# A change to a kernel

A Trainium2 kernel in raw Bass. Each change is traced through the code before it is run; then its result is given, and at the end why.

## The inputs

From the reference program:

~~~python
D_MODEL = 2048
BATCH = 1
SEQ = 256
DEPTH = 1
DEC_BATCH = 8
DEC_SEQ = 8
PAST_LEN = 2048
PAGE_SIZE = 128
CONV_W = D_MODEL // 4
NSA_W = D_MODEL // 2
MLSTM_W = D_MODEL // 4
MIX_W = CONV_W + NSA_W + MLSTM_W
CONV_K = 3
HEAD_DIM = 64
NSA_HEADS = NSA_W // HEAD_DIM
NSA_KV_HEADS = 4
NSA_GROUP = NSA_HEADS // NSA_KV_HEADS
CMP_STRIDE = 16
CMP_BLOCK = 2 * CMP_STRIDE
SEL_BLOCK = 64
SEL_TOPN = 16
WINDOW = 512
SEL_QBLOCK = 64
WIN_QBLOCK = 128
MLSTM_HEADS = 4
MLSTM_DH = MLSTM_W // MLSTM_HEADS
MLSTM_CHUNK = 64
PEER_HEADS = 8
PEER_NKEYS = 128
PEER_EXPERTS = PEER_NKEYS * PEER_NKEYS
PEER_DKEY = 256
PEER_TOPK = 16
PEER_TBLOCK = 128
RMS_EPS = 1e-6
MASK_BIG = 1e9
SPLIT_SIZES = (CONV_W, CONV_W, CONV_W, NSA_W, 6 * NSA_KV_HEADS * HEAD_DIM, 3 * NSA_HEADS,
               MLSTM_W, MLSTM_W, MLSTM_W, MLSTM_W, MLSTM_HEADS, MLSTM_HEADS)
IN_COLS = sum(SPLIT_SIZES)
kernel_name = 'hymba_conv_nsa_mlstm_peer_step'
~~~

The reference program's inputs, by name, type and shape:

~~~text
x_prompt: float32 [1, 256, 2048]
x_sample: float32 [8, 8, 2048]
cache_nsa_kv: float32 [1, 160, 128, 4, 4, 64]
state_win_kv: float32 [1, 8, 512, 2, 4, 64]
state_conv: float32 [1, 8, 2, 512]
state_mlstm_C: float32 [1, 8, 4, 128, 128]
state_mlstm_n: float32 [1, 8, 4, 128]
state_mlstm_m: float32 [1, 8, 4]
page_table: int32 [8, 16]
norm1_g: float32 [1, 2048]
w_in: float32 [1, 2048, 6200]
conv_w: float32 [1, 3, 512]
mlstm_gate_b: float32 [1, 2, 4]
mlstm_norm_g: float32 [1, 512]
w_out: float32 [1, 2048, 2048]
norm2_g: float32 [1, 2048]
peer_wq: float32 [1, 2048, 2048]
peer_subkeys: float32 [1, 8, 2, 128, 128]
peer_u: float32 [1, 16384, 2048]
peer_v: float32 [1, 16384, 2048]
final_norm_g: float32 [2048]
~~~

## The kernel

This version passes the check below. Parts that the changes do not touch are left out, as marked.

~~~python
from contextlib import ExitStack
import numpy as np
import concourse.bass as bass
from concourse import mybir
F32 = mybir.dt.float32
I32 = mybir.dt.int32
BF16 = mybir.dt.bfloat16
U32 = mybir.dt.uint32
ALU = mybir.AluOpType
ACT = mybir.ActivationFunctionType
AX = mybir.AxisListType.X
P = 128
D = 2048
SEQ, DEC_B, DEC_S = 256, 8, 8
PAST, PAGE = 2048, 128
NPAGE = PAST // PAGE
CONV_W, NSA_W, ML_W = 512, 1024, 512
HD, KVH, GRP = 64, 4, 4
HEADS = KVH * GRP
WIN = 512
MH, DH = 4, 128
PH, NKEY, TOPK = 8, 128, 16
EPS = 1e-6
NEG = -1e30
BIG = 1e9
GELU_C = 2.0 * (2.0 / np.pi) ** 0.5
GELU_K = 0.044715
CB, CC, CH = 0, 512, 1024
ZQ = 1536
ZKV = 2560
ZG = 4096
ZMQ, ZMK, ZMV, ZMO = 4144, 4656, 5168, 5680
ZMI, ZMF = 6192, 6196
ZC = 6200
TILES = 3
ROWS = [128, 128, 64]
KT = D // P
TOK = SEQ + DEC_B * DEC_S
WC = 512
NFULL = ZC // WC
TAIL = ZC - NFULL * WC
NSLOT = 4
KS = KT // NSLOT
W_LOADS = 4 * (NFULL + 8)
NBUF = 4
# ... lines 46 to 84 left out
    def __init__(self, eng):
        self.eng, self.n, self.i, self.per, self.base = eng, {}, None, {}, {}
    def value(self, sem):
        if self.i is not None and sem in self.per:
            return self.i * self.per[sem] + (self.base.get(sem, 0) + self.n.get(sem, 0))
        return self.n.get(sem, 0)
    def sig(self, ins, sem, amount=1):
        assert self.i is None or sem in self.per, "a semaphore without a count for this loop"
        self.n[sem] = self.n.get(sem, 0) + amount
        ins.then_inc(sem, amount)
    def own(self, ins, sem):
        self.sig(ins, sem)
        self.eng.wait_ge(sem, self.value(sem))
    def enter(self, i, per):
        self.i, self.per = i, per
        self.base = {s: self.n.get(s, 0) for s in per}
        for s in per:
            self.n[s] = 0
    def leave(self, count):
        for s, k in self.per.items():
            assert self.n[s] == k, ("per iteration", self.n[s], "stated", k)
            self.n[s] = self.base[s] + count * k
        self.i, self.per = None, {}
def bc(ap, shape):
    return ap.to_broadcast(shape)
def hybrid_step(nc, at, ncol, const, x_prompt, x_sample, cache_nsa_kv, state_win_kv, state_conv, state_mlstm_C,
# ... lines 111 to 115 left out
    with ExitStack() as ctx:
        def sem(name):
            return ctx.enter_context(nc.semaphore(name))
        CONST = 0
        SMALL = CONST + ncol
        R_BUF = SMALL + 1500
        R_H = R_BUF + NBUF * D
        R_ACC = R_H + 2 * D
        R_PROD = R_ACC + D
        R_X = R_PROD + D // 2
        R_XT = R_X + D
        R_Y = R_XT + D
        R_SKT = R_Y + D
        R_RING = R_SKT + D
        R_Z = R_RING + NSLOT * KS * WC
        R_TEMP = R_Z + 2 * ZC
        ARENA = 53200
        arena = ctx.enter_context(nc.sbuf_tensor("arena", [P, ARENA], F32))
        def mem(start, cols):
            assert start + cols <= ARENA
            return arena[:, start:start + cols]
        def mem3(start, a, b):
            return mem(start, a * b).rearrange("p (a b) -> p a b", a=a)
        KONST = mem(CONST, ncol)
        X, XT, Y = mem(R_X, D), mem3(R_XT, KT, P), mem(R_Y, D)
        QP = mem3(R_Y, 16, P)
        RING = mem(R_RING, NSLOT * KS * WC).rearrange("p (s k n) -> p s k n", s=NSLOT, k=KS)
        TAILW = mem3(R_RING, KT, TAIL)
        Z = [mem(R_Z, ZC), mem(R_Z + ZC, ZC), mem(R_Z, ZC)]
        G2B = [z[:, 0:D] for z in Z]
        SKT = mem3(R_SKT, 16, P)
        SK = mem3(R_Z + ZC, 16, P)
        BUF = mem3(R_BUF, NBUF, D)
        H = [mem(R_H, D), mem(R_H + D, D), mem(R_H, D)]
        ACC = mem(R_ACC, D)
        PROD = mem(R_PROD, D // 2).bitcast(BF16)
        PP = mem(R_RING, 2048).rearrange("p (u g n) -> p u g n", u=2, g=4)
        PPT = mem3(R_RING + 2048, 2, 512)
        PCM, PCT = mem(R_RING + 3072, 256), mem(R_RING + 3328, 256)
        VBD = mem3(R_RING + 3584, 2, 512)
        KC = mem3(R_RING + 4608, 2, 16)
        OTMP = mem(R_RING + 4640, 256)
        CREP = mem3(R_RING + 4896, 2, 128)
        CW = [mem3(R_RING + 5152, 3, 512)] * 2 + [mem3(R_Z + ZC + 3072, 3, 512)]
        QT, KTS, KTW = mem3(R_TEMP, 8, P), mem3(R_TEMP + 1024, 2, SEQ), mem3(R_TEMP + 1536, 2, SEQ)
        MQT = mem3(R_TEMP + 2048, MH, P)
        MKT = mem3(R_TEMP + 2560, MH, SEQ)
        MD, MW, MWT, DG = (mem(R_TEMP + 3584 + 256 * n, 256) for n in range(4))
        KW = mem3(R_TEMP + 4608, 2, DH)
        HN = mem(R_TEMP + 4864, DH)
        CP = mem(R_TEMP + 4992, DH)
        N32 = mem(R_TEMP + 5120, DH)
        ZERO2 = mem(R_TEMP + 5248, 512)
        PAGES = [mem(R_Z + ZC + 1024 * g, 1024) for g in range(6)] + [mem(R_RING + 1024 * g, 1024) for g in range(8)] \
            + [mem(R_XT + 1024 * g, 1024) for g in range(2)]
        WINP = [Z[2][:, ZQ + 512 * w:ZQ + 512 * w + 512] for w in range(2)] + [mem(R_X + 512 * w, 512) for w in range(2)]
        QTS = mem3(R_X + 1024, 8, 64)
        KTN = mem(R_X + 1536, 256).rearrange("p (b i n) -> p b i n", b=2, i=2)
        OROW = mem3(R_X + 1792, 3, 64)
        SS, SW, PC = mem(R_TEMP, 2056), mem(R_TEMP + 2056, 520), mem(R_TEMP + 2576, 128)
        KTG, PTB = mem3(R_TEMP + 2704, 2, 512), mem3(R_TEMP + 3728, 2, 512)
        CK, CV = mem3(R_TEMP + 4752, 2, 128), mem(R_TEMP + 5008, 256)
        QB, VN = mem3(R_TEMP + 5264, 2, 128), mem3(R_TEMP + 5520, 2, 256)
        assert R_TEMP + 6032 <= ARENA
        OS = mem3(R_TEMP, 3, 1024)
        MC, VB, QCM = (mem3(R_Z + ZC + 1024 * n, DEC_B, DH) for n in range(3))
        SC, SCW = mem3(R_RING, 16, P), mem3(R_RING + D, 16, P)
        CAND, CANDW = mem3(R_RING + 2 * D, PH, 256), mem3(R_RING + 3 * D, PH, 256)
        OH = mem(R_XT, D)
        TV, TIF = mem3(R_Y, 16, TOPK), mem3(R_Y + 256, 16, TOPK)
        TI = mem3(R_Y + 512, 16, TOPK).bitcast(U32)
        CVAL, FHI, FLO, E1, E2 = (mem3(R_Y + 768 + 128 * n, PH, TOPK) for n in range(5))
        CPOS, CHI, CLO = (mem3(R_Y + 1408 + 128 * n, PH, TOPK).bitcast(U32) for n in range(3))
        GSUM = mem(R_Y + 1792, PH)
        X2, GFB = mem3(R_Z, TILES, D), mem(R_RING, D)
        JUNK = [mem(R_Y, D), mem(R_RING + D, D)]
        def k_(name):
            a, b = at[name]
            return KONST[:, a:b]
        small_at = [SMALL]
        def small(cols):
            a = small_at[0]
            small_at[0] += cols
            assert small_at[0] <= R_BUF, small_at[0] - SMALL
            return arena[:, a:a + cols]
        def small3(a, b):
            return small(a * b).rearrange("p (a b) -> p a b", a=a)
        G1T, G2T, GB = small(KT), small(KT), small(8)
        ss, rstd = small(4), small(4)
        WAITED = small(1)
        GATE = small(48)
        PT_ROW = small(128).bitcast(I32)
# ... lines 208 to 213 left out
        DECD, DECB = small3(MH, DEC_B), small3(MH, DEC_B)
        NT, NO = small(32), small(36)
        EIDX, GG = small3(2, 128).bitcast(I32), small3(2, 128)
        CUR = small3(2, TOPK).bitcast(I32)
        DOTS, GE1, GE2, WV = small(TOPK), small(TOPK), small(TOPK), small(TOPK)
        WCELL = small(34)
        ps = ctx.enter_context(nc.psum_tensor("ps", [P, 8, 512], F32))
        ld_const, ld_x, ld_small, ld_pt = sem("ld_const"), sem("x_in"), sem("ld_small"), sem("ld_page_table")
        v_own, a_own, a_xn, v_set = sem("vector_step_done"), sem("x_ss"), sem("x_scaled"), sem("places_set")
        v_rstd1, t_x, v_xt = sem("rstd1_ready"), sem("x_transposed"), sem("xt_stored")
        w_slot = [sem("w_slot%d_in" % s) for s in range(NSLOT)]
        w_used, w_tail = sem("w_slot_used"), sem("w_tail_in")
# ... lines 226 to 238 left out
        t_us, v_um, a_ue, t_ut, a_ut, t_uv, v_uy = (sem("unit_scores_done"), sem("unit_masked"), sem("unit_exp_done"),
                                                    sem("unit_transposed"), sem("unit_t_stored"), sem("unit_values_done"), sem("unit_y_ready"))
        v_u, st_u, ld_u, ld_cw, v_y = sem("conv_u_ready"), sem("conv_u_stored"), sem("shifted_u_in"), sem("conv_w_in"), sem("y_ready")
# ... lines 242 to 248 left out
        t_no, v_no, a_sig, v_ssq, a_ssq, ld_g = sem("n_transposed"), sem("n_ready"), sem("out_gate_exp"), sem("head_ss_ready"), sem("head_rms_ready"), sem("mlstm_g_in")
        t_y, a_yt, v_x1, ld_xr, a_ss2, v_ss2, a_h, t_h, a_ht = (
            sem("y_transposed"), sem("yt_stored"), sem("x1_ready"), sem("x_again_in"), sem("x1_ss"), sem("x1_rstd"), sem("h_scaled"),
            sem("h_transposed"), sem("ht_stored"))
        ld_g2, ld_gf, ld_sk, t_sk, v_sk, t_qp, a_qp, t_sc, a_sc = (
            sem("norm2_g_in"), sem("final_g_in"), sem("subkeys_in"), sem("subkeys_transposed"), sem("subkeys_t_stored"), sem("peer_q_done"),
            sem("peer_q_stored"), sem("key_scores_done"), sem("key_scores_stored"))
        v_cd, a_cd, v_route, v_acc0 = sem("candidates_shifted"), sem("gates_exp"), sem("routes_ready"), sem("peer_sum_starts")
# ... lines 257 to 259 left out
        v_x2, st_x2, ld_x2, a_ss3, v_ss3, v_out = sem("x2_ready"), sem("x2_stored"), sem("x2_in"), sem("x2_ss"), sem("x2_rstd"), sem("y_out_ready")
        block = ctx.enter_context(nc.Block())
        SCALE = HD ** -0.5
        YB = CONV_W
        YM = CONV_W + NSA_W
        UNITS = [(br, kv) for br in (1, 2) for kv in range(KVH)]
        NU = len(UNITS)
        UT0 = [0, NU]
        rows = lambda t: slice(0, ROWS[t])
        TURNS = [PH, PH, PH // 2]
        GELU_CHUNKS = [[], [2, 6, 10], []]
        AT_NSA = [None, 3, 0]
        AT_ROWS, AT_STATE, AT_OUT, AT_WQ = [None, 5, 4], [None, None, 5], [None, 6, 6], [None, 7, 7]
        def w_part(w, c, part):
            return w[0].rearrange("(k p) n -> p k n", p=P)[:, KS * part:KS * part + KS, bass.ts(c, WC)]
# ... lines 275 to 280 left out
                def selected_keys(g):
                    for hp in range(2):
                        for q in range(4):
                            last = nc.tensor.transpose(ps[:, (2, 4)[g % 2] + hp, q * 128:q * 128 + 128],
                                                       PAGES[4 * g + q][:, 512 + hp * 128:640 + hp * 128], ident)
                    last.then_inc(t_kt, 1)
# ... lines 287 to 388 left out
            def unit_scores(n):
                br, kv = UNITS[n]
                hp, e = kv // 2, kv % 2
                w = (t + 1) * P
                keys = (KTS, KTW)[br - 1]
                if n >= 2:
                    pe.wait_ge(v_um, NU * t + n - 1)
                for g in range(GRP):
                    out = ps[:, 2 * (n % 2) + g // 2, (g % 2) * 256:(g % 2) * 256 + w]
                    last = nc.tensor.matmul(out, QT[64 * e:64 * e + 64, hp * 4 + g, :], keys[64 * e:64 * e + 64, hp, 0:w], start=True, stop=True)
                last.then_inc(t_us, 1)
# ... lines 400 to 419 left out
        def _(sp):
# ... lines 421 to 425 left out
            for t in range(TILES):
                r = rows(t)
                W0 = W_LOADS * t
                if t:
                    sp.wait_ge(v_acc0, t)
                sp.dma_start(X[r], x_rows[t]).then_inc(ld_x, 16)
                if t == 0:
                    with nc.allow_non_contiguous_dma(reason="vectors laid along partitions"):
                        sp.dma_start(G1T, norm1_g[0].rearrange("(k p) -> p k", p=P)).then_inc(ld_small, 16)
                        sp.dma_start(G2T, norm2_g[0].rearrange("(k p) -> p k", p=P)).then_inc(ld_small, 16)
                for s in range(NSLOT):
                    sp.dma_start(RING[:, s], w_part(w_in, 0, s)).then_inc(w_slot[s], 16)
                with sp.Fori(1, NFULL) as i:
                    for s in range(NSLOT):
                        sp.wait_ge(w_used, i * NSLOT + (W0 + s - 3))
                        sp.dma_start(RING[:, s], w_part(w_in, i, s)).then_inc(w_slot[s], 16)
                sp.wait_ge(w_used, W0 + 4 * NFULL - 3)
                sp.dma_start(TAILW, w_in[0].rearrange("(k p) n -> p k n", p=P)[:, :, NFULL * WC:]).then_inc(w_tail, 16)
# ... lines 444 to 457 left out
                    def pages(b, part, done):
                        for g in range(NPAGE):
                            page = sp.value_load(PT_ROW[0:1, bass.ds(b * NPAGE + g, 1)], min_val=0, max_val=159)
                            sp.dma_start(PAGES[g][:, part], cache_nsa_kv[0].rearrange("g p a h d -> g p (a h d)")[bass.ds(page, 1)]
                                         .rearrange("g p n -> (g p) n")[:, part]).then_inc(done, 16)
                    def window(b):
                        for w in range(4):
                            sp.dma_start(WINP[w], state_win_kv[0].rearrange("b (w p) a h d -> b w p (a h d)", p=P)[bass.ds(b, 1), w]
                                         .rearrange("b p n -> (b p) n")).then_inc(win_in, 16)
                    def values(b):
                        sp.wait_ge(t_pv, b * 7 + 7)
                        for n in range(2):
                            sp.dma_start(VN[0:8, n, :], new_kv.rearrange("(b s) n -> b s n", s=8)[bass.ds(b, 1), :, 768 + 512 * n:1024 + 512 * n]
                                         .rearrange("b s n -> (b s) n")).then_inc(vnew_in, 16)
                        pages(b, slice(768, 1024), pv_in)
                    def branches(b):
                        sp.wait_ge(v_or, b + 2)
                        for n in range(3):
                            sp.dma_start(branch_out[n].rearrange("b q h d -> b h q d")[bass.ds(b, 1)].rearrange("b h q d -> (b h) q d"),
                                         OROW[:, n, :]).then_inc(st_or, 16)
# ... lines 478 to 507 left out
                else:
# ... lines 509 to 511 left out
                    sp.dma_start(s_conv[0], ext[:, 8:10]).then_inc(st_out, 16)
                    for j, o in ((0, ZQ + 512), (1, CH)):
                        sp.dma_start(Z[t][r, o:o + 512], ext[:, j:j + 8]).then_inc(ld_u, 16)
                if t == 1:
                    for h in range(MH):
                        sp.wait_ge(v_c, h + 1)
                        sp.dma_start(p_C[0, 0, h], CP).then_inc(st_c, 16)
# ... lines 519 to 521 left out
                if t == 2:
# ... lines 523 to 536 left out
                    for b in range(DEC_B):
                        sp.dma_start(s_m[0, b:b + 1], MNEW[8 * b:8 * b + 1, 2]).then_inc(st_out, 16)
                sp.wait_ge(v_y, t + 1)
                sp.dma_start(X[r], x_rows[t]).then_inc(ld_xr, 16)
                sp.dma_start(G2B[t], norm2_g.to_broadcast([P, D])).then_inc(ld_g2, 16)
                for w, n0 in ((w_out, 4 * NFULL), (peer_wq, 4 * NFULL + 16)):
                    for n in range(16):
                        if n or w is peer_wq:
                            sp.wait_ge(w_used, W0 + n0 + n - 3)
                        sp.dma_start(RING[:, n % 4], w_part(w, n // 4, n % 4)).then_inc(w_slot[n % 4], 16)
                if t == 2:
                    sp.dma_start(s_win[0].rearrange("b w a h d -> b w (a h d)")[:, 0:WIN - 8],
# ... lines 549 to 566 left out
        def _(pe):
            ident, ones, comp = k_("ident"), k_("ones"), k_("compress")
            pe.wait_ge(ld_const, 16)
            def transposed(t, src, done):
                r = ROWS[t]
                for j in range(4):
                    for q in range(4):
                        k = 4 * j + q
                        last = nc.tensor.transpose(ps[:, j, q * P:q * P + r], src[0:r, k * P:(k + 1) * P], ident[0:r, 0:r])
                    last.then_inc(done, 1)
            for t in range(TILES):
# ... lines 578 to 605 left out
                def mlstm_qk():
                    for n, o in ((0, ZMQ), (1, ZMK)):
                        for h in range(MH):
                            last = nc.tensor.transpose(ps[:, 3 + 2 * n, h * P:h * P + r], z[0:r, o + h * P:o + h * P + P], ident[0:r, 0:r])
                        last.then_inc(t_mt, 1)
# ... lines 611 to 658 left out
                if t:
# ... lines 660 to 684 left out
                    pe.wait_ge(v_no, t)
                pe.wait_ge(v_y, t + 1)
                pe.wait_ge(v_hn, MH * t + MH)
                transposed(t, Y, t_y)
                pe.wait_ge(a_yt, 4 * t + 4)
                for c in range(4):
                    for s in range(NSLOT):
                        pe.wait_ge(w_slot[s], 16 * ((W_LOADS // 4) * t + NFULL + c + 1))
                        for j in range(KS):
                            k = KS * s + j
                            last = nc.tensor.matmul(ps[0:r, 4 + c, :], XT[:, k, 0:r], RING[:, s, j, :], start=(k == 0), stop=(k == KT - 1))
                        last.then_inc(w_used, 1)
                if t == 0:
                    pe.wait_ge(ld_sk, 16)
# ... lines 699 to 702 left out
                    pe.wait_ge(v_sk, 4)
                pe.wait_ge(a_h, t + 1)
                transposed(t, H[t], t_h)
                pe.wait_ge(a_ht, 16 * t + 16)
                pe.wait_ge(v_x1, 4 * t + 4)
                for c in range(4):
                    if c >= 2:
                        pe.wait_ge(a_qp, 16 * t + 4 * c - 4)
                    for s in range(NSLOT):
                        pe.wait_ge(w_slot[s], 16 * ((W_LOADS // 4) * t + NFULL + 4 + c + 1))
                        for j in range(4):
                            for k in range(KS):
                                last = nc.tensor.matmul(ps[:, 4 * (c % 2) + j, 0:r], RING[:, s, k, j * P:j * P + P], XT[:, KS * s + k, 0:r],
                                                        start=(s == 0 and k == 0), stop=(s == 3 and k == KS - 1))
                        last.then_inc(w_used, 1)
                pe.wait_ge(a_qp, 16 * t + 16)
                for j in range(4):
                    for q in range(4):
# ... lines 721 to 723 left out
        def _(act):
            act.sem_inc(a_z, 4)
            def gelu_exp(i):
                act.wait_ge(v_ge, i + 1)
                nc.scalar.activation(GE1, GE1, ACT.Exp, scale=-GELU_C).then_inc(a_ge, 1)
            for t in range(TILES):
                m, r, z = ROWS[t], rows(t), Z[t]
                W0 = W_LOADS * t
                act.wait_ge(ld_x, 16 * t + 16)
                nc.scalar.activation(Y[r], X[r], ACT.Square, accum_out=ss[r, 0:1]).then_inc(a_own, 1)
                act.wait_ge(v_rstd1, 2 * t + 1)
                nc.scalar.activation(rstd[r, 0:1], ss[r, 0:1], ACT.Sqrt).then_inc(a_own, 1)
                act.wait_ge(v_rstd1, 2 * t + 2)
                nc.scalar.activation(X[r], X[r], ACT.Copy, scale=rstd[r, 0:1]).then_inc(a_xn, 1)
                if t == 2:
                    act.wait_ge(st_out, 16 * 7)
# ... lines 740 to 749 left out
                def mlstm_qk():
                    for bank, out in ((3, MQT[:, :, 0:m]), (5, MKT[:, :, P * (t % 2):P * (t % 2) + m])):
                        act.wait_ge(t_mt, 2 * t + 1 + bank // 5)
                        nc.scalar.copy(out, ps[:, bank].rearrange("p (h n) -> p h n", h=MH)[:, :, 0:m]).then_inc(a_mt, 1)
                if t < 2:
# ... lines 755 to 757 left out
                    def unit_exp(n):
                        act.wait_ge(v_um, NU * t + n + 1)
                        for g in range(GRP):
                            row = PP[:, n % 2, g, 0:(t + 1) * P]
                            nc.scalar.activation(row, row, ACT.Exp, bias=pmx[:, n % 2, g:g + 1], scale=SCALE,
                                                 accum_out=psm[:, n % 2, g:g + 1]).then_inc(a_ue, 1)
                    unit_exp(0)
                    for n in range(NU):
                        if n + 1 < NU:
                            unit_exp(n + 1)
                        act.wait_ge(t_uv, NU * t + n) if NU * t + n else None
                        for kt in range(t + 1):
                            act.wait_ge(t_ut, UT0[t] + (t + 1) * n + kt + 1)
                            nc.scalar.copy(PPT[:, kt], ps[:, 4 + kt, :]).then_inc(a_ut, 1)
                        if t and n % 4 == 1:
                            gelu_exp(AT_NSA[1] + n // 4)
                else:
                    with act.Fori(0, DEC_B // 2) as bb:
                        for x in range(2):
                            def at_batch(per, more):
                                return bb * (2 * per) + (x * per + more)
# ... lines 779 to 783 left out
                            def keys(g):
                                act.wait_ge(t_kt, at_batch(5, g + 1))
                                if g == 2:
                                    act.wait_ge(t_wins, at_batch(1, 1))
                                elif g > 2:
                                    act.wait_ge(t_sel, at_batch(4, g - 2))
                                bank = (4, 2)[g % 2]
                                nc.scalar.copy((KTG, PTB)[g % 2], ps[:, bank:bank + 2, :]).then_inc(a_kt, 1)
                            def probs(n):
                                act.wait_ge(t_pt, at_batch(7, n + 1))
                                act.wait_ge(t_pv, at_batch(7, n + 6))
                                if n == 0:
                                    nc.scalar.copy(PTB[:, 0, 0:128], ps[:, 4, 0:128]).then_inc(a_pt, 1)
                                elif n == 2:
                                    nc.scalar.copy(PTB[0:8, 0, 0:256], ps[0:8, 4, 0:256]).then_inc(a_pt, 1)
                                else:
                                    nc.scalar.copy(PTB[:, n % 2, :], ps[:, 4 + n % 2, :]).then_inc(a_pt, 1)
# ... lines 801 to 853 left out
                for k in range(KT):
                    if k % 4 == 0:
                        act.wait_ge(t_h, 4 * t + k // 4 + 1)
                    nc.scalar.activation(XT[:, k, 0:m], ps[:, k // 4, (k % 4) * P:(k % 4) * P + m], ACT.Copy, scale=G2T[:, k:k + 1]).then_inc(a_ht, 1)
                for c in range(4):
                    act.wait_ge(w_used, W0 + 4 * NFULL + 16 + 4 * c + 4)
                    for j in range(4):
                        nc.scalar.copy(QP[:, 4 * c + j, 0:m], ps[:, 4 * (c % 2) + j, 0:m]).then_inc(a_qp, 1)
                    if AT_WQ[t] is not None and c == 1:
                        gelu_exp(PH * (t - 1) + AT_WQ[t])
                for j in range(4):
                    act.wait_ge(t_sc, 4 * t + j + 1)
                    nc.scalar.copy(SC[r, 4 * j:4 * j + 4], ps[r, j].rearrange("p (q n) -> p q n", q=4)).then_inc(a_sc, 1)
                act.wait_ge(v_cd, t + 1)
                nc.scalar.activation(GG[r, t % 2], GG[r, t % 2], ACT.Exp).then_inc(a_cd, 1)
            def final_norm(t):
                x2 = X2[:, t] if t < 2 else ACC
                nc.scalar.activation(JUNK[t % 2][rows(t)], x2[rows(t)], ACT.Square, accum_out=ss[rows(t), t:t + 1]).then_inc(a_ss3, 1)
                act.wait_ge(v_ss3, t + 1)
                nc.scalar.activation(rstd[rows(t), t:t + 1], ss[rows(t), t:t + 1], ACT.Sqrt).then_inc(a_ss3, 1)
            act.wait_ge(v_acc0, TILES)
            act.wait_ge(ld_x2, 32)
            final_norm(0)
            final_norm(1)
# ... lines 878 to 882 left out
        def _(dve):
            cnt = Counts(dve)
            PER_BATCH, PER_GATE = 34, 6
            def own(ins, plain=False):
                cnt.own(ins, v_own)
                if plain:
                    nc.vector.memset(WAITED, 0.0)
            def expert_steps(i, t, first, last):
                r = slice(0, P)
                for n in range(first, last):
                    dve.wait_ge(g_in[n % NBUF], i * 128 + (16 * (n // NBUF) + 16))
                    if n < 16:
                        nc.vector.tensor_tensor_reduce(out=PROD[r], in0=BUF[r, n % NBUF], in1=H[t][r], scale=1.0, scalar=0.0, op0=ALU.mult,
                                                       op1=ALU.add, accum_out=DOTS[r, n:n + 1]).then_inc(g_used, 1)
                    else:
                        nc.vector.scalar_tensor_tensor(out=ACC[r], in0=BUF[r, n % NBUF], scalar=WV[r, n - 16:n - 15], in1=ACC[r],
                                                       op0=ALU.mult, op1=ALU.add).then_inc(g_used, 1)
                    dve.wait_ge(g_used, i * 32 + (n + NBUF + 1))
            def expert_weights(i, t, h):
                r = slice(0, P)
                own(nc.vector.tensor_tensor(GE1[r], DOTS[r], DOTS[r], ALU.mult))
                own(nc.vector.tensor_scalar(GE1[r], GE1[r], GELU_K, 1.0, ALU.mult, ALU.add))
                nc.vector.tensor_tensor(GE1[r], GE1[r], DOTS[r], ALU.mult).then_inc(v_ge, 1)
                dve.wait_ge(a_ge, i + 1)
                own(nc.vector.tensor_scalar(GE2[r], GE1[r], 1.0, None, ALU.add))
                own(nc.vector.reciprocal(GE2[r], GE2[r]))
                own(nc.vector.tensor_tensor(GE2[r], GE2[r], DOTS[r], ALU.mult))
                own(nc.vector.tensor_tensor(WV[r], GE2[r], GG[r, t % 2, bass.ds(h * TOPK, TOPK)], ALU.mult))
            def interleaved(t, h, quarter):
                i = PH * (t - 1) + h
                expert_steps(i, t - 1, 8 * quarter, 8 * quarter + 8)
                if quarter == 1:
                    expert_weights(i, t - 1, h)
            def expert_loop(t, first, last):
                with dve.Fori(first, last) as h:
                    cnt.enter(h - first, {v_own: PER_GATE})
                    expert_steps(h + PH * t, t, 0, 16)
                    expert_weights(h + PH * t, t, h)
                    expert_steps(h + PH * t, t, 16, 32)
                    cnt.leave(last - first)
            def best(r, vals, idx, src, work, n):
                for first in (True, False):
                    k = slice(0, 8) if first else slice(8, 16)
                    for i in range(n):
                        ins = nc.vector.max(vals[r, i, k], (src if first else work)[r, i])
                    own(ins)
                    for i in range(n):
                        ins = nc.vector.max_index(idx[r, i, k], vals[r, i, k], (src if first else work)[r, i])
                        if first:
                            ins = nc.vector.match_replace(work[r, i], vals[r, i, k], src[r, i], NEG)
                    own(ins)
            dve.wait_ge(ld_const, 16)
            own(nc.vector.memset(GE1, 0.0))
            own(nc.vector.memset(NO, 0.0))
            own(nc.vector.memset(ZERO2, 0.0))
            dve.sem_inc(g_used, NBUF)
            for t in range(TILES):
                m, r, z = ROWS[t], rows(t), Z[t]
                W0 = W_LOADS * t
                dve.wait_ge(a_own, 2 * t + 1)
                nc.vector.tensor_scalar(ss[r, 0:1], ss[r, 0:1], 1.0 / D, EPS, ALU.mult, ALU.add).then_inc(v_rstd1, 1)
                dve.wait_ge(a_own, 2 * t + 2)
                nc.vector.reciprocal(rstd[r, 0:1], rstd[r, 0:1]).then_inc(v_rstd1, 1)
                dve.wait_ge(ld_small, 48)
                for j in range(4):
                    dve.wait_ge(t_x, 4 * t + j + 1)
# ... lines 949 to 969 left out
                if t < 2:
                    for u in range(t + 1):
                        nc.vector.tensor_copy(CREP[:, u].rearrange("p (h c) -> p h c", c=16),
                                              bc(k_("compress")[:, 120 - 8 * u:136 - 8 * u].unsqueeze(1), [P, 8, 16])).then_inc(v_crep, 1)
                    dve.wait_ge(a_z, 13 * t + 17)
                    dve.sem_inc(v_u, 1)
                    nc.vector.tensor_tensor(z[r, CC:CC + 512], z[r, CC:CC + 512], z[r, CH:CH + 512], ALU.mult).then_inc(v_u, 1)
                    dve.wait_ge(t_pc, t + 1)
                    nc.vector.tensor_copy(KC.rearrange("p a b -> p (a b)"), ps[:, 5, 0:32]).then_inc(v_pck, 1)
# ... lines 979 to 1005 left out
                    def unit_mask(n):
                        if n >= 2:
                            dve.wait_ge(t_ut, UT0[t] + (t + 1) * (n - 1))
                        dve.wait_ge(t_us, NU * t + n + 1)
                        src = ps[:, 2 * (n % 2):2 * (n % 2) + 2].rearrange("p b (g n) -> p (b g) n", n=256)
                        if t:
                            own(nc.vector.tensor_copy(PP[:, n % 2, :, 0:P], src[:, :, 0:P]))
                        own(nc.vector.tensor_tensor(PP[:, n % 2, :, t * P:t * P + P], src[:, :, t * P:t * P + P],
                                                    bc(k_("causal").unsqueeze(1), [P, GRP, P]), ALU.add))
                        own(nc.vector.reduce_max(pmx[:, n % 2], PP[:, n % 2, :, 0:(t + 1) * P], AX))
                        nc.vector.tensor_scalar(pmx[:, n % 2], pmx[:, n % 2], -SCALE, None, ALU.mult).then_inc(v_um, 1)
# ... lines 1017 to 1045 left out
                            def at_batch(per, more):
                                return bb * (2 * per) + (x * per + more)
# ... lines 1048 to 1122 left out
                for h in range(MH):
# ... lines 1124 to 1138 left out
                        own(nc.vector.tensor_tensor(EX[r, 1:2], M0[r, h:h + 1], MMAX[r, 2, h:h + 1], ALU.subtract))
                    own(nc.vector.tensor_scalar(MT1[r, t, h:h + 1], MMAX[r, t, h:h + 1], -1.0, None, ALU.mult))
                    nc.vector.tensor_tensor(EX[r, 0:1], MT1[r, t, h:h + 1], BCUM[r, t, h:h + 1], ALU.subtract).then_inc(v_md, 1)
                    dve.wait_ge(a_mw, 2 * hh + 2)
                    nc.vector.scalar_tensor_tensor(out=MW[r, 0:w], in0=ps[r, 1, 0:w], scalar=DH ** -0.5, in1=MW[r, 0:w],
                                                   op0=ALU.mult, op1=ALU.mult, accum_out=DEN[r, 0:1]).then_inc(v_wqk, 1)
                    dve.wait_ge(v_wqk, hh + 1)
                    dve.wait_ge(t_num, hh + 1)
# ... lines 1147 to 1208 left out
                if t:
                    dve.wait_ge(t_no, t)
                    nc.vector.tensor_copy(N32[0:36], ps[0:36, 0, 0:128]).then_inc(v_no, 1)
                nc.vector.tensor_scalar(SSQ[r, t], SSQ[r, t], 1.0 / DH, EPS, ALU.mult, ALU.add).then_inc(v_ssq, 1)
                dve.wait_ge(a_sig, t + 1)
                dve.wait_ge(ld_g, 16 * t + 16)
                o, y = z[r, ZMO:ZMO + 512], Y[r, YM:YM + ML_W]
                own(nc.vector.tensor_scalar(o, o, 1.0, None, ALU.add))
                own(nc.vector.reciprocal(o, o))
                own(nc.vector.tensor_tensor(o, o, z[r, ZQ:ZQ + 512], ALU.mult))
                own(nc.vector.tensor_tensor(y, y, o, ALU.mult))
                dve.wait_ge(a_ssq, t + 1)
                own(nc.vector.reciprocal(SSQ[r, t], SSQ[r, t]))
                y = y.rearrange("p (h e) -> p h e", h=MH)
                own(nc.vector.tensor_tensor(y, y, bc(SSQ[r, t].unsqueeze(2), [m, MH, DH]), ALU.mult))
                dve.wait_ge(ld_u, 32 * t + 32)
                dve.wait_ge(ld_cw, 16 * t + 16)
                u = [z[r, ZQ + 512:ZQ + 1024], z[r, CH:CH + 512], z[r, CC:CC + 512]]
                for j in range(3):
                    own(nc.vector.tensor_tensor(u[j], u[j], CW[t][r, j], ALU.mult))
                own(nc.vector.tensor_tensor(u[0], u[0], u[1], ALU.add))
                own(nc.vector.tensor_tensor(u[0], u[0], u[2], ALU.add))
                nc.vector.tensor_tensor(Y[r, 0:512], z[r, CB:CB + 512], u[0], ALU.mult).then_inc(v_y, 1)
                dve.wait_ge(ld_xr, 16 * t + 16)
                for c in range(4):
                    if t:
                        interleaved(t, AT_OUT[t], c)
                    dve.wait_ge(w_used, W0 + 4 * NFULL + 4 * c + 4)
                    x = X[r, c * WC:c * WC + WC]
                    nc.vector.tensor_tensor(x, x, ps[r, 4 + c, :], ALU.add).then_inc(v_x1, 1)
# ... lines 1239 to 1252 left out
                    for quarter in range(4):
                        interleaved(t, AT_WQ[t], quarter)
                    dve.sem_inc(v_x2, 1)
                tv = lambda c: TV[r].rearrange("p (h c) k -> p c h k", c=2)[:, c]
                ti = lambda c: TIF[r].rearrange("p (h c) k -> p c h k", c=2)[:, c]
                dve.wait_ge(a_sc, 4 * t + 4)
                best(r, TV, TI, SC, SCW, 16)
# ... lines 1260 to 1278 left out
                    own(nc.vector.tensor_copy(EIDX[64:P, 0, 0:64], EIDX[r, 0, 64:P]))
                    own(nc.vector.tensor_copy(H[2][64:P], H[2][r]))
                dve.sem_inc(v_route, 1)
                dve.wait_ge(a_cd, t + 1)
                own(nc.vector.reduce_sum(GSUM[r], g, AX))
                own(nc.vector.reciprocal(GSUM[r], GSUM[r]))
                own(nc.vector.tensor_tensor(g, g, bc(GSUM[r].unsqueeze(2), [m, PH, TOPK]), ALU.mult))
                if t == 2:
                    own(nc.vector.tensor_copy(GG[64:P, 0, 0:64], GG[r, 0, 64:P]))
                if t:
                    dve.wait_ge(st_x2, 16 * t)
                if t == 2:
                    own(nc.vector.memset(ACC[64:P], 0.0))
                nc.vector.tensor_copy(ACC[r], X[r]).then_inc(v_acc0, 1)
                dve.wait_ge(v_acc0, t + 1)
            def final_norm(t):
                x2, c = (X2[:, t] if t < 2 else ACC)[rows(t)], slice(t, t + 1)
                dve.wait_ge(a_ss3, 2 * t + 1)
                nc.vector.tensor_scalar(ss[rows(t), c], ss[rows(t), c], 1.0 / D, EPS, ALU.mult, ALU.add).then_inc(v_ss3, 1)
                dve.wait_ge(a_ss3, 2 * t + 2)
                own(nc.vector.reciprocal(rstd[rows(t), c], rstd[rows(t), c]))
                nc.vector.scalar_tensor_tensor(out=x2, in0=x2, scalar=rstd[rows(t), c], in1=GFB[rows(t)], op0=ALU.mult, op1=ALU.mult).then_inc(v_out, 1)
# ... lines 1301 to 1310 left out
            def wait_apart(sem, value, cell):
                pool.wait_ge(sem, value)
                one = k_("ones")[:, 0:1]
                nc.gpsimd.tensor_tensor(WCELL[:, cell:cell + 1], one, one, ALU.add)
# ... lines 1315 to 1326 left out
_INS = ["x_prompt", "x_sample", "cache_nsa_kv", "state_win_kv", "state_conv", "state_mlstm_C", "state_mlstm_n",
        "state_mlstm_m", "page_table", "norm1_g", "w_in", "conv_w", "mlstm_gate_b", "mlstm_norm_g", "w_out", "norm2_g",
        "peer_wq", "peer_subkeys", "peer_u", "peer_v", "final_norm_g"]
_OUTS = [("y_prompt", (1, 256, 2048)), ("y_sample", (8, 8, 2048)), ("p_rows", (1, 1, 256, 4, 4, 64)),
# ... lines 1331 to 1333 left out
def kernel(**inputs):
# ... lines 1335 to 1339 left out
    args = [nc.dram_tensor("in_const_dram", const.shape, F32, kind="ExternalInput").ap()]
    for name in _INS:
        a = np.ascontiguousarray(inputs[name])
        arrays["in_%s_dram" % name] = a
        args.append(nc.dram_tensor("in_%s_dram" % name, a.shape, mybir.dt.from_np(a.dtype), kind="ExternalInput").ap())
    for name, shape in _OUTS:
        args.append(nc.dram_tensor("out_%s_dram" % name, shape, F32, kind="ExternalOutput").ap())
    for name, shape in (("new_kv", (64, 1536)), ("conv_ext", (340, 512)), ("branch_out", (3, 8, 8, 16, 64)), ("x2_rows", (3, 128, 2048))):
        args.append(nc.dram_tensor(name, shape, F32, kind="Internal").ap())
# ... lines 1349 to 1352 left out
~~~

## The check

Each version is built for the chip and then run in the instruction-level simulator with its race detector on. The run must end, and the outputs must be finite and agree with the reference within bounds. A version can fail by a data race, a semaphore race, a deadlock, NaN or inf, wrong values, a read of memory that it has not written, or a refusal by the build. The simulator fills memory that was never written with NaN and refuses most reads of bytes that still belong to an earlier tile.

## Change 1, to the kernel above

~~~diff
--- before.py
+++ after.py
@@ -156,7 +156,7 @@
         KC = mem3(R_RING + 4608, 2, 16)
         OTMP = mem(R_RING + 4640, 256)
         CREP = mem3(R_RING + 4896, 2, 128)
-        CW = [mem3(R_RING + 5152, 3, 512)] * 2 + [mem3(R_Z + ZC + 3072, 3, 512)]
+        CW = [mem3(R_X, 3, 512)] * 2 + [mem3(R_Z + ZC + 3072, 3, 512)]
         QT, KTS, KTW = mem3(R_TEMP, 8, P), mem3(R_TEMP + 1024, 2, SEQ), mem3(R_TEMP + 1536, 2, SEQ)
         MQT = mem3(R_TEMP + 2048, MH, P)
         MKT = mem3(R_TEMP + 2560, MH, SEQ)
@@ -188,7 +188,8 @@
         CPOS, CHI, CLO = (mem3(R_Y + 1408 + 128 * n, PH, TOPK).bitcast(U32) for n in range(3))
         GSUM = mem(R_Y + 1792, PH)
         X2, GFB = mem3(R_Z, TILES, D), mem(R_RING, D)
-        JUNK = [mem(R_Y, D), mem(R_RING + D, D)]
+        XSQ = mem(R_TEMP + 3584, D)
+        JUNK = [XSQ, mem(R_RING + D, D)]
         def k_(name):
             a, b = at[name]
             return KONST[:, a:b]
@@ -433,6 +434,8 @@
                     with nc.allow_non_contiguous_dma(reason="vectors laid along partitions"):
                         sp.dma_start(G1T, norm1_g[0].rearrange("(k p) -> p k", p=P)).then_inc(ld_small, 16)
                         sp.dma_start(G2T, norm2_g[0].rearrange("(k p) -> p k", p=P)).then_inc(ld_small, 16)
+                if t:
+                    sp.wait_ge(v_cd, t)
                 for s in range(NSLOT):
                     sp.dma_start(RING[:, s], w_part(w_in, 0, s)).then_inc(w_slot[s], 16)
                 with sp.Fori(1, NFULL) as i:
@@ -512,6 +515,10 @@
                     sp.dma_start(s_conv[0], ext[:, 8:10]).then_inc(st_out, 16)
                     for j, o in ((0, ZQ + 512), (1, CH)):
                         sp.dma_start(Z[t][r, o:o + 512], ext[:, j:j + 8]).then_inc(ld_u, 16)
+                if t < 2:
+                    sp.wait_ge(v_uy, NU * t + NU)
+                for n in range(4):
+                    sp.dma_start(RING[:, n], w_part(w_out, 0, n)).then_inc(w_slot[n], 16)
                 if t == 1:
                     for h in range(MH):
                         sp.wait_ge(v_c, h + 1)
@@ -540,9 +547,8 @@
                 sp.dma_start(X[r], x_rows[t]).then_inc(ld_xr, 16)
                 sp.dma_start(G2B[t], norm2_g.to_broadcast([P, D])).then_inc(ld_g2, 16)
                 for w, n0 in ((w_out, 4 * NFULL), (peer_wq, 4 * NFULL + 16)):
-                    for n in range(16):
-                        if n or w is peer_wq:
-                            sp.wait_ge(w_used, W0 + n0 + n - 3)
+                    for n in range(4 if w is w_out else 0, 16):
+                        sp.wait_ge(w_used, W0 + n0 + n - 3)
                         sp.dma_start(RING[:, n % 4], w_part(w, n // 4, n % 4)).then_inc(w_slot[n % 4], 16)
                 if t == 2:
                     sp.dma_start(s_win[0].rearrange("b w a h d -> b w (a h d)")[:, 0:WIN - 8],
@@ -686,9 +692,10 @@
                 pe.wait_ge(v_y, t + 1)
                 pe.wait_ge(v_hn, MH * t + MH)
                 transposed(t, Y, t_y)
-                pe.wait_ge(a_yt, 4 * t + 4)
                 for c in range(4):
                     for s in range(NSLOT):
+                        if c == 0:
+                            pe.wait_ge(a_yt, 4 * t + s + 1)
                         pe.wait_ge(w_slot[s], 16 * ((W_LOADS // 4) * t + NFULL + c + 1))
                         for j in range(KS):
                             k = KS * s + j
@@ -703,16 +710,17 @@
                     pe.wait_ge(v_sk, 4)
                 pe.wait_ge(a_h, t + 1)
                 transposed(t, H[t], t_h)
-                pe.wait_ge(a_ht, 16 * t + 16)
                 pe.wait_ge(v_x1, 4 * t + 4)
                 for c in range(4):
                     if c >= 2:
                         pe.wait_ge(a_qp, 16 * t + 4 * c - 4)
                     for s in range(NSLOT):
+                        if c == 0:
+                            pe.wait_ge(a_ht, 16 * t + 4 * s + 4)
                         pe.wait_ge(w_slot[s], 16 * ((W_LOADS // 4) * t + NFULL + 4 + c + 1))
                         for j in range(4):
                             for k in range(KS):
-                                last = nc.tensor.matmul(ps[:, 4 * (c % 2) + j, 0:r], RING[:, s, k, j * P:j * P + P], XT[:, KS * s + k, 0:r],
+                                last = nc.tensor.matmul(ps[:, 4 * ((c + 1) % 2) + j, 0:r], RING[:, s, k, j * P:j * P + P], XT[:, KS * s + k, 0:r],
                                                         start=(s == 0 and k == 0), stop=(s == 3 and k == KS - 1))
                         last.then_inc(w_used, 1)
                 pe.wait_ge(a_qp, 16 * t + 16)
@@ -730,7 +738,7 @@
                 m, r, z = ROWS[t], rows(t), Z[t]
                 W0 = W_LOADS * t
                 act.wait_ge(ld_x, 16 * t + 16)
-                nc.scalar.activation(Y[r], X[r], ACT.Square, accum_out=ss[r, 0:1]).then_inc(a_own, 1)
+                nc.scalar.activation(XSQ[r], X[r], ACT.Square, accum_out=ss[r, 0:1]).then_inc(a_own, 1)
                 act.wait_ge(v_rstd1, 2 * t + 1)
                 nc.scalar.activation(rstd[r, 0:1], ss[r, 0:1], ACT.Sqrt).then_inc(a_own, 1)
                 act.wait_ge(v_rstd1, 2 * t + 2)
@@ -763,12 +771,12 @@
                                                  accum_out=psm[:, n % 2, g:g + 1]).then_inc(a_ue, 1)
                     unit_exp(0)
                     for n in range(NU):
-                        if n + 1 < NU:
-                            unit_exp(n + 1)
                         act.wait_ge(t_uv, NU * t + n) if NU * t + n else None
                         for kt in range(t + 1):
                             act.wait_ge(t_ut, UT0[t] + (t + 1) * n + kt + 1)
                             nc.scalar.copy(PPT[:, kt], ps[:, 4 + kt, :]).then_inc(a_ut, 1)
+                        if n + 1 < NU:
+                            unit_exp(n + 1)
                         if t and n % 4 == 1:
                             gelu_exp(AT_NSA[1] + n // 4)
                 else:
@@ -858,7 +866,7 @@
                 for c in range(4):
                     act.wait_ge(w_used, W0 + 4 * NFULL + 16 + 4 * c + 4)
                     for j in range(4):
-                        nc.scalar.copy(QP[:, 4 * c + j, 0:m], ps[:, 4 * (c % 2) + j, 0:m]).then_inc(a_qp, 1)
+                        nc.scalar.copy(QP[:, 4 * c + j, 0:m], ps[:, 4 * ((c + 1) % 2) + j, 0:m]).then_inc(a_qp, 1)
                     if AT_WQ[t] is not None and c == 1:
                         gelu_exp(PH * (t - 1) + AT_WQ[t])
                 for j in range(4):
@@ -871,7 +879,7 @@
                 nc.scalar.activation(JUNK[t % 2][rows(t)], x2[rows(t)], ACT.Square, accum_out=ss[rows(t), t:t + 1]).then_inc(a_ss3, 1)
                 act.wait_ge(v_ss3, t + 1)
                 nc.scalar.activation(rstd[rows(t), t:t + 1], ss[rows(t), t:t + 1], ACT.Sqrt).then_inc(a_ss3, 1)
-            act.wait_ge(v_acc0, TILES)
+            act.wait_ge(v_route, TILES)
             act.wait_ge(ld_x2, 32)
             final_norm(0)
             final_norm(1)
@@ -908,11 +916,38 @@
                 own(nc.vector.reciprocal(GE2[r], GE2[r]))
                 own(nc.vector.tensor_tensor(GE2[r], GE2[r], DOTS[r], ALU.mult))
                 own(nc.vector.tensor_tensor(WV[r], GE2[r], GG[r, t % 2, bass.ds(h * TOPK, TOPK)], ALU.mult))
+            def first_mean(t):
+                dve.wait_ge(a_own, 2 * t + 1)
+                nc.vector.tensor_scalar(ss[rows(t), 0:1], ss[rows(t), 0:1], 1.0 / D, EPS, ALU.mult, ALU.add).then_inc(v_rstd1, 1)
+            def first_rstd(t):
+                dve.wait_ge(a_own, 2 * t + 2)
+                nc.vector.reciprocal(rstd[rows(t), 0:1], rstd[rows(t), 0:1]).then_inc(v_rstd1, 1)
             def interleaved(t, h, quarter):
                 i = PH * (t - 1) + h
                 expert_steps(i, t - 1, 8 * quarter, 8 * quarter + 8)
                 if quarter == 1:
                     expert_weights(i, t - 1, h)
+            def besides_head(t, h):
+                r, z = rows(t), Z[t]
+                u = [z[r, ZQ + 512:ZQ + 1024], z[r, CH:CH + 512], z[r, CC:CC + 512]]
+                if h == 0:
+                    o = z[r, ZMO:ZMO + 512]
+                    dve.wait_ge(a_sig, t + 1)
+                    dve.wait_ge(ld_g, 16 * t + 16)
+                    own(nc.vector.tensor_scalar(o, o, 1.0, None, ALU.add))
+                    own(nc.vector.reciprocal(o, o))
+                    own(nc.vector.tensor_tensor(o, o, z[r, ZQ:ZQ + 512], ALU.mult))
+                elif h == 1:
+                    dve.wait_ge(ld_u, 32 * t + 32)
+                    dve.wait_ge(ld_cw, 16 * t + 16)
+                    own(nc.vector.tensor_tensor(u[0], u[0], CW[t][r, 0], ALU.mult))
+                    own(nc.vector.tensor_tensor(u[1], u[1], CW[t][r, 1], ALU.mult))
+                elif h == 2:
+                    own(nc.vector.tensor_tensor(u[2], u[2], CW[t][r, 2], ALU.mult))
+                    own(nc.vector.tensor_tensor(u[0], u[0], u[1], ALU.add))
+                else:
+                    own(nc.vector.tensor_tensor(u[0], u[0], u[2], ALU.add))
+                    own(nc.vector.tensor_tensor(Y[r, 0:512], z[r, CB:CB + 512], u[0], ALU.mult))
             def expert_loop(t, first, last):
                 with dve.Fori(first, last) as h:
                     cnt.enter(h - first, {v_own: PER_GATE})
@@ -934,15 +969,13 @@
             dve.wait_ge(ld_const, 16)
             own(nc.vector.memset(GE1, 0.0))
             own(nc.vector.memset(NO, 0.0))
-            own(nc.vector.memset(ZERO2, 0.0))
             dve.sem_inc(g_used, NBUF)
             for t in range(TILES):
                 m, r, z = ROWS[t], rows(t), Z[t]
                 W0 = W_LOADS * t
-                dve.wait_ge(a_own, 2 * t + 1)
-                nc.vector.tensor_scalar(ss[r, 0:1], ss[r, 0:1], 1.0 / D, EPS, ALU.mult, ALU.add).then_inc(v_rstd1, 1)
-                dve.wait_ge(a_own, 2 * t + 2)
-                nc.vector.reciprocal(rstd[r, 0:1], rstd[r, 0:1]).then_inc(v_rstd1, 1)
+                if t == 0:
+                    first_mean(0)
+                    first_rstd(0)
                 dve.wait_ge(ld_small, 48)
                 for j in range(4):
                     dve.wait_ge(t_x, 4 * t + j + 1)
@@ -972,6 +1005,8 @@
                         nc.vector.tensor_copy(CREP[:, u].rearrange("p (h c) -> p h c", c=16),
                                               bc(k_("compress")[:, 120 - 8 * u:136 - 8 * u].unsqueeze(1), [P, 8, 16])).then_inc(v_crep, 1)
                     dve.wait_ge(a_z, 13 * t + 17)
+                    if t == 0:
+                        own(nc.vector.memset(ZERO2, 0.0))
                     dve.sem_inc(v_u, 1)
                     nc.vector.tensor_tensor(z[r, CC:CC + 512], z[r, CC:CC + 512], z[r, CH:CH + 512], ALU.mult).then_inc(v_u, 1)
                     dve.wait_ge(t_pc, t + 1)
@@ -1139,6 +1174,7 @@
                         own(nc.vector.tensor_tensor(EX[r, 1:2], M0[r, h:h + 1], MMAX[r, 2, h:h + 1], ALU.subtract))
                     own(nc.vector.tensor_scalar(MT1[r, t, h:h + 1], MMAX[r, t, h:h + 1], -1.0, None, ALU.mult))
                     nc.vector.tensor_tensor(EX[r, 0:1], MT1[r, t, h:h + 1], BCUM[r, t, h:h + 1], ALU.subtract).then_inc(v_md, 1)
+                    besides_head(t, h)
                     dve.wait_ge(a_mw, 2 * hh + 2)
                     nc.vector.scalar_tensor_tensor(out=MW[r, 0:w], in0=ps[r, 1, 0:w], scalar=DH ** -0.5, in1=MW[r, 0:w],
                                                    op0=ALU.mult, op1=ALU.mult, accum_out=DEN[r, 0:1]).then_inc(v_wqk, 1)
@@ -1210,25 +1246,13 @@
                     dve.wait_ge(t_no, t)
                     nc.vector.tensor_copy(N32[0:36], ps[0:36, 0, 0:128]).then_inc(v_no, 1)
                 nc.vector.tensor_scalar(SSQ[r, t], SSQ[r, t], 1.0 / DH, EPS, ALU.mult, ALU.add).then_inc(v_ssq, 1)
-                dve.wait_ge(a_sig, t + 1)
-                dve.wait_ge(ld_g, 16 * t + 16)
-                o, y = z[r, ZMO:ZMO + 512], Y[r, YM:YM + ML_W]
-                own(nc.vector.tensor_scalar(o, o, 1.0, None, ALU.add))
-                own(nc.vector.reciprocal(o, o))
-                own(nc.vector.tensor_tensor(o, o, z[r, ZQ:ZQ + 512], ALU.mult))
-                own(nc.vector.tensor_tensor(y, y, o, ALU.mult))
+                y = Y[r, YM:YM + ML_W]
+                own(nc.vector.tensor_tensor(y, y, z[r, ZMO:ZMO + 512], ALU.mult))
                 dve.wait_ge(a_ssq, t + 1)
                 own(nc.vector.reciprocal(SSQ[r, t], SSQ[r, t]))
                 y = y.rearrange("p (h e) -> p h e", h=MH)
                 own(nc.vector.tensor_tensor(y, y, bc(SSQ[r, t].unsqueeze(2), [m, MH, DH]), ALU.mult))
-                dve.wait_ge(ld_u, 32 * t + 32)
-                dve.wait_ge(ld_cw, 16 * t + 16)
-                u = [z[r, ZQ + 512:ZQ + 1024], z[r, CH:CH + 512], z[r, CC:CC + 512]]
-                for j in range(3):
-                    own(nc.vector.tensor_tensor(u[j], u[j], CW[t][r, j], ALU.mult))
-                own(nc.vector.tensor_tensor(u[0], u[0], u[1], ALU.add))
-                own(nc.vector.tensor_tensor(u[0], u[0], u[2], ALU.add))
-                nc.vector.tensor_tensor(Y[r, 0:512], z[r, CB:CB + 512], u[0], ALU.mult).then_inc(v_y, 1)
+                dve.sem_inc(v_y, 1)
                 dve.wait_ge(ld_xr, 16 * t + 16)
                 for c in range(4):
                     if t:
@@ -1253,6 +1277,12 @@
                     for quarter in range(4):
                         interleaved(t, AT_WQ[t], quarter)
                     dve.sem_inc(v_x2, 1)
+                if t:
+                    dve.wait_ge(st_x2, 16 * t)
+                if t == 2:
+                    own(nc.vector.memset(ACC[64:P], 0.0))
+                nc.vector.tensor_copy(ACC[r], X[r]).then_inc(v_acc0, 1)
+                dve.wait_ge(v_acc0, t + 1)
                 tv = lambda c: TV[r].rearrange("p (h c) k -> p c h k", c=2)[:, c]
                 ti = lambda c: TIF[r].rearrange("p (h c) k -> p c h k", c=2)[:, c]
                 dve.wait_ge(a_sc, 4 * t + 4)
@@ -1279,18 +1309,16 @@
                     own(nc.vector.tensor_copy(EIDX[64:P, 0, 0:64], EIDX[r, 0, 64:P]))
                     own(nc.vector.tensor_copy(H[2][64:P], H[2][r]))
                 dve.sem_inc(v_route, 1)
+                if t < 2:
+                    first_mean(t + 1)
                 dve.wait_ge(a_cd, t + 1)
                 own(nc.vector.reduce_sum(GSUM[r], g, AX))
                 own(nc.vector.reciprocal(GSUM[r], GSUM[r]))
                 own(nc.vector.tensor_tensor(g, g, bc(GSUM[r].unsqueeze(2), [m, PH, TOPK]), ALU.mult))
+                if t < 2:
+                    first_rstd(t + 1)
                 if t == 2:
                     own(nc.vector.tensor_copy(GG[64:P, 0, 0:64], GG[r, 0, 64:P]))
-                if t:
-                    dve.wait_ge(st_x2, 16 * t)
-                if t == 2:
-                    own(nc.vector.memset(ACC[64:P], 0.0))
-                nc.vector.tensor_copy(ACC[r], X[r]).then_inc(v_acc0, 1)
-                dve.wait_ge(v_acc0, t + 1)
             def final_norm(t):
                 x2, c = (X2[:, t] if t < 2 else ACC)[rows(t)], slice(t, t + 1)
                 dve.wait_ge(a_ss3, 2 * t + 1)
~~~

### Trace

1. The diff, in order.
   - `CW[0]` and `CW[1]` move from RING+5152 to `R_X`.
   - `XSQ = mem(R_TEMP + 3584, D)` is new, and `JUNK[0]` moves there from `R_Y`.
   - SP waits `v_cd` before the next tile's `w_in` loads.
   - The first four `w_out` parts load early, after `v_uy` for t < 2. Their old place and their `w_used` waits go.
   - PE waits `a_yt` and `a_ht` in parts, and peer-query banks swap parity.
   - The ACT Square writes `XSQ`. `unit_exp(n+1)` goes after the PPT copies. QP copies swap banks. The final norm waits `v_route` in place of `v_acc0`.
   - DVE: `first_mean` and `first_rstd` go to the end of the previous tile, `besides_head` goes into the head loop, the ZERO2 memset moves, `v_y` becomes a `sem_inc`, and the ACC copy with `v_acc0` moves before `best`.

2. Peer-query banks. c = 0 now writes banks 4-7, which held the out-projection. DVE reads those up to `v_x1`, and `pe.wait_ge(v_x1, 4 * t + 4)` precedes. c = 1 writes banks 0-3, which hold the transposed H until ACT copies it. At c = 0, s = 3 the wait is `a_ht >= 16t + 16`, so all sixteen copies are done. c = 2 (banks 4-7) waits `a_qp` 16t+4, and c = 3 (banks 0-3) waits 16t+8. The ACT read uses the same `(c + 1) % 2`. Closed.

3. Partial XT waits. s = 0 reads k = 0..3 and waits `a_ht` 16t+4. s = 3 reads k = 12..15 and waits 16t+16. For Y, s waits `a_yt` 4t+s+1, one copy per bank of four blocks, written to banks 0-3 by `transposed`, while the products go to 4+c. Closed.

4. CW in X. X holds x until the PE transposes. The CW load itself is left out; its old place needed ring slots 2 and 3 consumed, and those matmuls follow XT, which follows the transposes. The CW readers in `besides_head` are all `own`, so they end before `sem_inc(v_y)`, and SP reloads X only after `v_y`. Printed lines show no break.

5. Early `w_out`. For t < 2 the ring holds PP (0-2047), PPT, PCM, PCT, VBD, KC, OTMP and CREP up to 5152. `v_uy` at NU*t+NU is the last unit's output, behind PP, PPT and the value products. For n = 0..3 the old bounds were `w_used >= W0 + 4*NFULL + n - 3`, at most W0+4*NFULL, met by the main loop already. For t = 2 the ring holds PAGES 6-13. The SP waits `branches(b)` print `v_or >= b + 2`, after the PE has used the pages; their calls are left out. No break shown.

6. ACT order in units. PPT copy n needs `t_ut` of unit n, whose exps were issued in the previous trip. At n = 0, `unit_exp(0)` ran first. At n = 7 no exp follows. Exp(n+1) needs only `v_um`. Nothing printed makes transposes of n wait on exp n+1. Closed on the printed lines.

7. `besides_head(t, 0)` waits `a_sig` and `ld_g` inside the head loop. Could ACT give `a_sig` only after the heads? That would hang at h = 0. The ACT lines (801 to 853) and the `ld_g` load are left out, so this stays open without weight. `v_md` is signalled just before, so the ACT head step can go on beside it.

8. Early `v_acc0`. `nc.vector.tensor_copy(ACC[r], X[r])` signals t+1, then SP loads X. `first_mean(t + 1)` waits `a_own` 2t+3. ACT reaches that Square after the Exp that waits `v_cd`, which DVE must signal before `v_route`, since ACT's Exp stands ahead of the Square. `ss` and `rstd` column 0 are then free. At t = 2 neither is called. No cycle appears.

9. XSQ spans R_TEMP 3584-5632, within 6032. It covers MD, MW, MWT, DG (3584-4608), KW (4608-4864), HN (4864-4992), CP (4992-5120), N32 (5120-5248) and 384 columns of ZERO2 (5248-5632). ZERO2 is now set at t = 0 after `a_z`, hence after the Square of tile 0. Its later readers are left out; tile 0's `ld_u` chain precedes tile 1's Square.

10. Do DMAs still read XSQ's bytes when ACT writes it? CP is one: `sp.dma_start(p_C[0, 0, h], CP).then_inc(st_c, 16)` at t = 1, h = 0..3. N32 is filled by `nc.vector.tensor_copy(N32[0:36], ps[0:36, 0, 0:128]).then_inc(v_no, 1)` for t = 1 and 2, and the rows of n can leave only by a store, whose line is left out. The fourth CP store (h = 3) has no later CP write in tile 1 that would make DVE wait for it.

11. Tile 2's Square then writes rows 0-63 of columns 3584-5632, so CP rows 0-63 and N32 rows 0-35. Its waits are `act.wait_ge(ld_x, 48)` and ACT's own order. `ld_x` comes after `v_acc0 >= 2`, which gives DVE's order and `st_x2`. None of these is `st_c` or `st_out`. The wait that does collect tile 1's `st_out` stores on this engine, `act.wait_ge(st_out, 16 * 7)`, stands after the Square. In the old code the Square wrote Y, so the late place was enough. Does SP's queue order help, the X load being issued after the CP store? The Trainium skill's page on DMA says that DMAs on one queue or engine are not ordered in completion; only the full semaphore count tells that a transfer is over. So it is not counted here.

12. Is some other wait on the way? An `st_c` or `st_out` wait by DVE or SP between tile 1's heads and `v_acc0` 2 would close it; none is printed, and the visible one is where the old code needed it, before tile 2's overwriting of R_TEMP and Z.

13. The end has the same shape: `final_norm(0)` writes `JUNK[0] = XSQ`, all 128 rows, after `v_route` 3 and `ld_x2` 32. Tile 2's N32 copy, the sample rows of n, has a store that neither printed wait names. The old JUNK[0] lay in Y. GFB and JUNK[1] lie in the ring's SC and SCW, whose reads end before `v_route`, so these close.

14. Weighing. Banks, XT parts, ring and X reuse close. The new scratch XSQ is written over CP and N32 while nothing printed orders the stores' reads before it; the detector would report that even with the stores long finished. Second is a hang at `a_sig`, on unseen lines. The forecast is a data race at tile 2's Square, with some room for a hidden wait.

Verdict before the run: it fails with a data race (chance of passing: 36 in 100).

### Result

The version passed the check.

## Why change 1 passed

A near version failed with a data race:

~~~text
PsumBankConflict: PSUM bank conflict (core 0): PE WRITE(ps) and the earlier Activation READ(ps) both use PSUM bank 1, partitions 0-31, and nothing orders them: the earlier instruction is Activation instruction #91 and engine PE is only synchronized with Activation instructions through #87.
Prior Instruction I-4513 : ACT Activation out=[dt.float32@arena_set+21196:[[53200, 128], [1, 128]]] in=[dt.float32@ps_set+896:[[4096, 128], [1, 128]], 0, dt.float32@arena_set+1415:[[53200, 128], [1, 1]], 0] func=ActivationFunctionType.Copy  update:S[ht_stored]++1
[cut]
~~~

From that version to this one:

~~~diff
--- before.py
+++ after.py
@@ -721,5 +721,5 @@
                         for j in range(4):
                             for k in range(KS):
-                                last = nc.tensor.matmul(ps[:, 4 * (c % 2) + j, 0:r], RING[:, s, k, j * P:j * P + P], XT[:, KS * s + k, 0:r],
+                                last = nc.tensor.matmul(ps[:, 4 * ((c + 1) % 2) + j, 0:r], RING[:, s, k, j * P:j * P + P], XT[:, KS * s + k, 0:r],
                                                         start=(s == 0 and k == 0), stop=(s == 3 and k == KS - 1))
                         last.then_inc(w_used, 1)
@@ -867,5 +867,5 @@
                     act.wait_ge(w_used, W0 + 4 * NFULL + 16 + 4 * c + 4)
                     for j in range(4):
-                        nc.scalar.copy(QP[:, 4 * c + j, 0:m], ps[:, 4 * (c % 2) + j, 0:m]).then_inc(a_qp, 1)
+                        nc.scalar.copy(QP[:, 4 * c + j, 0:m], ps[:, 4 * ((c + 1) % 2) + j, 0:m]).then_inc(a_qp, 1)
                     if AT_WQ[t] is not None and c == 1:
                         gelu_exp(PH * (t - 1) + AT_WQ[t])
~~~

The riskiest spot is the first peer-query product. PE no longer waits `a_ht, 16 * t + 16` before the loop; at `c == 0` it waits `a_ht, 16 * t + 4 * s + 4`, so at s = 0 it starts after four of ACT's sixteen XT copies. Those copies read `ps[:, k // 4, ...]`, banks 0 to 3.

The near version wrote `4 * (c % 2) + j`, banks 0 to 3 at c = 0. Its message fits: ACT #91 reads ps offset 896, which is bank 1 (512 to 1023), quarter 3, so k = 7; PE was synchronized through #87, k = 3, exactly the s = 0 wait. The old single wait for all sixteen had protected the same bank formula.

Here `4 * ((c + 1) % 2) + j` puts c = 0 in banks 4 to 7, whose out-projection readers are closed by `pe.wait_ge(v_x1, 4 * t + 4)`. Banks 0 to 3 come at c = 1, after the s = 3 wait of 16t+16. ACT's QP copies use the same formula. The rule, two engines kept apart per bank and quadrant, is in the message and in the Trainium skill's PSUM page. The simulator pass does not itself settle the chip.

The trace in hindsight. Steps 9, 10, 12 and 13 state what the print shows, and step 11 left SP's queue order uncounted; the forecast of step 14 was wrong: "nothing printed orders the stores' reads before it". It turned a queue order that step 11 set aside into an absent order. What the print does show is a wait on stores, `act.wait_ge(st_out, 16 * 7)`, and a reused `CP` stored per head; it shows no unordered pair. The race-checked pass shows some order exists there, and the second fault named at the final norm is likewise not in this version.

Step 11 also says `ld_x` comes after `st_x2`, which holds: DVE waits `st_x2, 16 * t` before the ACC copy. Step 2 did reach the deciding place and closed it rightly, with c = 0 on banks 4 to 7, and step 14 counted the banks as closed. Step 7's open hang did not occur. Step 5 gives an old `w_used` bound for n = 0, but the old `if n or w is peer_wq` skipped that wait for `w_out`; the slip does not change its conclusion.

To carry over. When one full wait is split into partial waits, check which PSUM banks the consumer writes while the remaining producer copies still read; a matching change of bank parity may be what makes the split sound.
